# A change to a kernel

A Trainium2 kernel in raw Bass. Each change is traced through the code before it is run; then its result is given, and at the end why.

## The inputs

From the reference program:

~~~python
D_MODEL = 1024
BATCH = 1
SEQ = 512
DEPTH = 1
RET_HEADS = 4
RET_DK = 256
RET_DV = 512
RET_QK = RET_HEADS * RET_DK
RET_V = RET_HEADS * RET_DV
RET_CHUNK = 128
ROPE_BASE = 10000.0
LRU_WIDTH = 1536
LRU_BLOCKS = 8
LRU_BLOCK = LRU_WIDTH // LRU_BLOCKS
CONV_WIDTH = 4
LRU_C = 8.0
N_GROUPS = 4
EXPERTS_PER_GROUP = 8
N_EXPERTS = N_GROUPS * EXPERTS_PER_GROUP
TOP_K = 2
D_EXPERT = 512
MOE_ROWS = 128
IN_WIDTHS = (RET_QK, RET_QK, RET_V, RET_V, LRU_WIDTH, LRU_WIDTH, 2 * D_MODEL)
LN_EPS = 1e-5
DEEPNORM_ALPHA = (2.0 * DEPTH) ** 0.25
DEEPNORM_BETA = (8.0 * DEPTH) ** -0.25
kernel_name = 'hybrid_retention_rglru_hmoe_deepnorm'
~~~

The reference program's inputs, by name, type and shape:

~~~text
x: float32 [1, 512, 1024]
w_in: float32 [1, 1024, 11264]
b_merge: float32 [1, 2048]
conv_w: float32 [1, 4, 1536]
conv_b: float32 [1, 1536]
w_rg_r: float32 [1, 8, 192, 192]
b_rg_r: float32 [1, 1536]
w_rg_i: float32 [1, 8, 192, 192]
b_rg_i: float32 [1, 1536]
lru_lambda: float32 [1, 1536]
w_ret_o: float32 [1, 2048, 1024]
w_lru_o: float32 [1, 1536, 1024]
w_out: float32 [1, 1024, 1024]
ln1_g: float32 [1, 1024]
ln1_b: float32 [1, 1024]
w_group: float32 [1, 1024, 4]
b_group: float32 [1, 4]
w_exp_router: float32 [1, 1024, 32]
b_exp_router: float32 [1, 32]
w_e_gate: float32 [1, 32, 1024, 512]
w_e_up: float32 [1, 32, 1024, 512]
w_e_down: float32 [1, 32, 512, 1024]
ln2_g: float32 [1, 1024]
ln2_b: float32 [1, 1024]
~~~

## The kernel

This version passes the check below. Parts that the changes do not touch are left out, as marked.

~~~python
from contextlib import ExitStack
import numpy as np
import concourse.bass as bass
from concourse import mybir
F32 = mybir.dt.float32
F32R = mybir.dt.float32r
BF16 = mybir.dt.bfloat16
I32 = mybir.dt.int32
ALU = mybir.AluOpType
ACT = mybir.ActivationFunctionType
AX = mybir.AxisListType.X
ds = bass.ds
P = 128
TOKENS, D = 512, 1024
TT = TOKENS // P
KD = D // P
# ... lines 17 to 19 left out
GROUPS, PER_GROUP, EXPERTS, FE = 4, 8, 32, 512
# ... lines 21 to 28 left out
BLOCKS = TOKENS // ROWS
MAX_OVERFLOW = (2 * TOKENS) // ROWS - 1
# ... lines 31 to 33 left out
NEAR = 4
# ... lines 35 to 38 left out
V_CONV_W, V_CONV_B, V_BR, V_BI, V_LAM, V_MERGE, V_ROWS = 0, 48, 60, 72, 84, 96, 112
# ... lines 40 to 60 left out
        self.at = (base, i, per, ring)
# ... lines 62 to 70 left out
        self.eng, self.sem, self.done, self.more = eng, sem, 0, 0
# ... lines 72 to 74 left out
    def wait(self):
        self.eng.wait_ge(self.sem, self.done + self.more)
# ... lines 77 to 81 left out
def layer(nc, io, out):
    ctx = ExitStack()
    with ctx:
        BASE = 16896
        ctx.enter_context(nc.sbuf_tensor("fence", [P, 53000], F32))
        def at(name, kb, shape, dt=F32):
            return nc.alloc_sbuf_tensor_at(name, shape, dt, offset=BASE + int(kb * 1024))
        def sem(name):
            return ctx.enter_context(nc.semaphore(name))
        bank = ctx.enter_context(nc.psum_tensor("bank", [P, 8, 512], F32))
        xt_hi, xt_lo = at("xt_hi", 0, [P, KD, TOKENS], F32R), at("xt_lo", 16, [P, KD, TOKENS], F32R)
        raw = at("raw", 32, [P, RING, 1024])
        w_hi, w_lo = at("w_hi", 48, [P, RING, 1024], F32R), at("w_lo", 64, [P, RING, 1024], F32R)
        merge = at("merge", 80, [P, KD, TOKENS])
# ... lines 96 to 99 left out
        lru_hi, lru_lo = at("lru_hi", 96, [P, WT, TOKENS], F32R), at("lru_lo", 120, [P, WT, TOKENS], F32R)
        u_ext = at("u_ext", 144, [P, 3, TOKENS + 4])
        conv = at("conv", 151, [P, 3, TOKENS])
        conv_hi, conv_lo = at("conv_hi", 157, [P, 3, TOKENS], F32R), at("conv_lo", 163, [P, 3, TOKENS], F32R)
        gelu, gelu_odd = at("gelu", 169, [P, 3, TOKENS]), at("gelu_odd", 92, [P, 2, TOKENS])
        def gelu_at(b, j):
            return gelu_odd[:, j - 1, :] if b and j else gelu[:, j, :]
        r_t, i_t, s_t = at("r_t", 175, [P, 3, TOKENS]), at("i_t", 181, [P, 3, TOKENS]), at("s_t", 187, [P, 3, TOKENS])
        inv = at("inv", 193, [P, TOKENS])
        acc = at("acc", 96, [P, KD, TOKENS])
        p_hi, p_lo, p_f = at("p_hi", 112, [P, 1280], F32R), at("p_lo", 117, [P, 1280], F32R), at("p_f", 122, [P, 1280])
        ret_hi, ret_lo = at("ret_hi", 112, [P, 4, TOKENS], F32R), at("ret_lo", 120, [P, 4, TOKENS], F32R)
        qk_hi, qk_lo = at("qk_hi", 128, [P, 4, TOKENS], F32R), at("qk_lo", 136, [P, 4, TOKENS], F32R)
        v_hi, v_lo = at("v_hi", 144, [P, TT, DV], F32R), at("v_lo", 152, [P, TT, DV], F32R)
        normed = at("normed", 160, [P, TT, DV])
        gated = at("gated", 168, [P, 4, TOKENS])
        rope = at("rope", 176, [P, 2, TOKENS])
        decay = at("decay", 180, [P, HEADS, TOKENS])
        rope_a, rope_b = at("rope_a", 188, [P, TOKENS]), at("rope_b", 190, [P, TOKENS])
        rope_o = at("rope_o", 192, [P, 4, TOKENS])
        g_ret = at("g_ret", 176, [P, KD, TOKENS])
# ... lines 121 to 125 left out
        x2_t = at("x2_t", 192, [P, 2, D])
# ... lines 127 to 130 left out
        pick = at("pick", 132, [P, TOKENS], F32R)
# ... lines 132 to 134 left out
        iota_t = at("iota_t", 142, [P, TOKENS])
        pick_last = at("pick_last", 130, [P, TOKENS], F32R)
# ... lines 137 to 144 left out
        def small(name, cols, dt=F32, size=4):
            t = at(name, c[0], [P, cols], dt)
            c[0] += (cols * size + 31) // 32 * 32 / 1024
            return t
        ident = small("ident", P)
# ... lines 150 to 154 left out
        cur_v = cur[:, :].rearrange("p (b k j) -> p b k j", b=2, k=7)
        stats, mv = small("stats", 12 * TT), small("mv", 2)
        scale_v = small("scale_v", 3)
        wts = small("wts", 8)
        lists = small("lists", LIST_COLS, I32)
        cur_rate = small("cur_rate", 12)
        first_x, first_t, first_w = small("first_x", EXPERTS, I32), small("first_t", EXPERTS), small("first_w", EXPERTS)
        cur_t, cur_w = small("cur_t", 1), small("cur_w", 1)
        ovf_row = small("ovf_row", 2 * 16 + 1, I32)
        assert c[0] <= 207.4, c[0]
        rt_kb = [200.0]
        def rt(name, shape, dt=F32, size=4):
# ... lines 167 to 175 stand in the diff
        assert rt_kb[0] <= 204.25
        ids = at("ids", 136, [P, 2 * TT, 2 * EXPERTS])
        sel = at("sel", 203, [P, TT, ROWS])
        rows_0 = at("rows_0", 138, [P, D // 2])
        hot_r = at("hot_r", 130, [P, 2 * TT, ROWS])
        masked = at("masked", 132, [P, TT * 32])
        prod, mem = at("prod", 132, [P, 2 * TT, 32]), at("mem", 133, [P, 2 * TT, 32])
        over, over_r, over_s = at("over", 134, [P, OVER]), at("over_r", 135, [P, OVER]), at("over_s", 132, [P, OVER])
        mem_bf = at("mem_bf", 135, [P, TT * 32], BF16)
        ones_bf, tri_bf = at("ones_bf", 140, [P, P], BF16), at("tri_bf", 140.25, [P, P], BF16)
        iota_r, over_c = at("iota_r", 140.5, [P, ROWS]), at("over_c", 140.75, [P, OVER])
        addr_f, val_f = at("addr_f", 141.625, [P, 16]), at("val_f", 141.6875, [P, 8])
        part, ovf_col = at("part", 141.71875, [P, 1]), at("ovf_col", 141.75, [P, 1])
        x2_dram = nc.dram_tensor("x2_dram", [TOKENS, D], F32).ap()
# ... lines 190 to 195 left out
        lam_e, rate_ok, pads_ok = sem("lam_e"), sem("rate_ok"), sem("pads_ok")
        rg_in, rg_hi_ok, rg_split, rg_done = sem("rg_in"), sem("rg_hi_ok"), sem("rg_split"), sem("rg_done")
        cur_ok, u_out, conv_ok, conv_hi_ok, conv_split = sem("cur_ok"), sem("u_out"), sem("conv_ok"), sem("conv_hi_ok"), sem("conv_split")
        gelu_ok, gates_ok, tanh_ok, decay_ok, sqrt_ok, tail_ok, conv_read, lru_split = sem("gelu_ok"), sem("gates_ok"), sem("tanh_ok"), sem("decay_ok"), sem("sqrt_ok"), sem("tail_ok"), sem("conv_read"), sem("lru_split")
        grec_ok, lo_ok = sem("grec_ok"), sem("lo_ok")
        tables_in = sem("tables_in")
        roped, qk_hi_ok, qk_split = sem("roped"), sem("qk_hi_ok"), sem("qk_split")
        v_hi_ok, v_split = sem("v_hi_ok"), sem("v_split")
        scored, masked_ok, p_hi_ok, p_split, pv_ok = sem("scored"), sem("masked_ok"), sem("p_hi_ok"), sem("p_split"), sem("pv_ok")
        silu_ok, var_ok, std_ok, rstd_ok, normed_ok = sem("silu_ok"), sem("var_ok"), sem("std_ok"), sem("rstd_ok"), sem("normed_ok")
        turned, retf_ok, ret_hi_ok, ret_split, ret_out = sem("turned"), sem("retf_ok"), sem("ret_hi_ok"), sem("ret_split"), sem("ret_out")
        gret_ok, acc_ok, merged, mrg_hi_ok, mrg_split = sem("gret_ok"), sem("acc_ok"), sem("merged"), sem("mrg_hi_ok"), sem("mrg_split")
# ... lines 208 to 213 stand in the diff
        list_empty, exp_ok, members_ok, ranked, ovf_ok, ovf_turned, addr_ok = (sem(n) for n in ("list_empty", "exp_ok", "members_ok", "ranked", "ovf_ok", "ovf_turned", "addr_ok"))
        list_set, scattered, lists_in, idx_ok, ovf_ready, x2a_ok = (sem(n) for n in ("list_set", "scattered", "lists_in", "idx_ok", "ovf_ready", "x2a_ok"))
        hot_r_ok, ids_ok, ids_w_ok, first_built, first_idx = (sem(n) for n in ("hot_r_ok", "ids_ok", "ids_w_ok", "first_built", "first_idx"))
        sel_ok, xg_clear, picked, rows_ok, xe_rest = (sem(n) for n in ("sel_ok", "xg_clear", "picked", "rows_ok", "xe_rest"))
        first_ready = sem("first_ready")
        m_loaded = [sem(f"m_loaded{k}") for k in range(MRING)]
        m_done = sem("m_done")
        xg_in, xe_turned, xe_ok = sem("xg_in"), sem("xe_turned"), sem("xe_ok")
        m_silu, h_ok, h_turned, ht_ok = sem("m_silu"), sem("h_ok"), sem("h_turned"), sem("ht_ok")
        pick_ok, yhi_ok, ylo_ok, z_made, z_added = sem("pick_ok"), sem("yhi_ok"), sem("ylo_ok"), sem("z_made"), sem("z_added")
        ovf_in, cur_w_ok, marks = sem("ovf_in"), sem("cur_w_ok"), sem("marks")
        pe_marks, x_idx_set = sem("pe_marks"), sem("x_idx_set")
# ... lines 226 to 228 left out
        w_in = io["w_in"][0].rearrange("(k p) n -> p k n", p=P)
        w_lru = io["w_lru_o"][0].rearrange("(k p) n -> p k n", p=P)
        w_ret = io["w_ret_o"][0].rearrange("(k p) n -> p k n", p=P)
        w_out = io["w_out"][0].rearrange("(k p) n -> k p n", p=P)
        w_gate = io["w_e_gate"][0].rearrange("e (a p b) n -> p e a (b n)", p=P, b=NEAR)
        w_up = io["w_e_up"][0].rearrange("e (a p b) n -> p e a (b n)", p=P, b=NEAR)
        w_down = io["w_e_down"][0].rearrange("e (h p b) n -> p e h (b n)", p=P, b=2)
        x_view = io["x"][0].rearrange("(t p) d -> t p d", p=P)
        out_view = out[0].rearrange("(t p) d -> t p d", p=P)
        def row(v):
            return v.rearrange("a n -> (a n)").partition_broadcast(P)
        block = ctx.enter_context(nc.Block())
        @block.sync
        def _(sp):
# ... lines 243 to 250 left out
            for name, r, n in vectors:
                src = io[name][0]
                src = src.rearrange("k (t p) -> (k t) p", p=P) if name == "conv_w" else src.rearrange("(t p) -> t p", p=P)
                sp.dma_start(vec_rows[r:r + n, :], src).then_inc(vec_in, 16)
            def load_gates(s):
                sp.wait_ge(rg_split, s + 1)
                for g, w in enumerate((io["w_rg_r"][0], io["w_rg_i"][0])):
                    a = w[ds(2 * s, 1)].rearrange("a i o -> (a i) o")
                    b = w[ds(2 * s + 1, 1)].rearrange("a i o -> (a i) o")
                    for rows, part, block in ((slice(0, P), 0, a[0:128]), (slice(0, 64), 2, a[128:192])):
                        for dst, src in [(0, slice(0, BLOCK))] if g == 0 else [(BLOCK, slice(P, BLOCK)), (BLOCK + 64, slice(0, P))]:
                            sp.dma_start(rg_raw[rows, part, dst:dst + src.stop - src.start], block[:, src]).then_inc(rg_in, 16)
                    for rows, part, block in ((slice(64, P), 2, b[0:64]), (slice(0, P), 1, b[64:192])):
                        for dst, src in [(BLOCK, slice(0, BLOCK))] if g == 0 else [(0, slice(64, BLOCK)), (P, slice(0, 64))]:
# ... lines 265 to 287 left out
                for j in range(4):
                    load_cols(u.ahead(4 + j), h * DV + (OFF_G + P * j))
            def load_ret(h, u):
                for j in range(4):
                    rows = w_ret[:, ds(4 * h, 4), 256 * j:256 * j + 256] if not isinstance(h, int) else w_ret[:, 4 * h:4 * h + 4, 256 * j:256 * j + 256]
                    load(u.ahead(j), 1024, rows, 4)
            sp.wait_ge(lru_split, WT + 3)
            sp.wait_ge(conv_split, WT)
            sp.dma_start(rope[:, :, :], io["rope"].rearrange("a p n -> p a n")).then_inc(tables_in, 16)
            sp.dma_start(decay[:, :, :], io["decay"].rearrange("h p n -> p h n")).then_inc(tables_in, 16)
            sp.wait_ge(rg_done, 24 + 6)
            w_rt_v = w_rt[:, :].rearrange("p (k n) -> p k n", k=KD)
            for a in range(KD // NEAR):
# ... lines 301 to 308 stand in the diff
                load_qk(h + 1, Unit(U_HEAD, 8, h, 16))
                load_ret(h, Unit(U_HEAD, 12, h, 16))
            load_vg(HEADS - 1, Unit(U_LAST))
            for k in range(KD):
                load_cols(Unit(U_GRET, k), OFF_MERGE + P * k)
            load_ret(HEADS - 1, Unit(U_RET3))
            for k in range(KD):
                u = Unit(U_OUT, k)
                sp.wait_ge(split_done, u.n + 1)
                sp.dma_start(raw[:, u.slot, :], w_out[k]).then_inc(loaded[u.slot], 16)
            def load_x2(t):
                sp.wait_ge(units_done, U_RET3 + t + 1 + RING)
                sp.dma_start(x2[:, t, :], x_view[t]).then_inc(res_in, 16)
            for t in (0, 1):
                load_x2(t)
            sp.wait_ge(split_done, U_OUT + 6 + RING)
            sp.dma_start(ln1[:, 0, :], row(io["ln1_g"])).then_inc(ln1_in, 16)
            sp.wait_ge(qk_split, 4 * HEADS)
            sp.dma_start(ln1_b_in[:, :], row(io["ln1_b"])).then_inc(ln1_in, 16)
            for t in (2, 3):
                load_x2(t)
            def load_m(n, src):
                if n == 2:
                    sp.wait_ge(mrg_split, KD)
                if n == 6:
                    sp.wait_ge(split_done, U_END + RING)
                if n == 9:
                    sp.wait_ge(proj_ok, TT)
# ... lines 337 to 343 stand in the diff
                    sp.wait_ge(m_done, n + 1 - MRING)
                sp.dma_start(m_raw[n % MRING][:, :].rearrange("p (k n) -> p k n", k=src.shape[1]), src).then_inc(m_loaded[n % MRING], 16)
            def expert(w, e, k0, k1):
                return w[:, ds(e, 1), k0:k1, :].rearrange("p e k n -> p (e k) n")
            def load_gate_up(e):
                for half in range(2):
                    load_m(gu_unit(e) + 2 * half, expert(w_gate, e, half, half + 1))
                    load_m(gu_unit(e) + 2 * half + 1, expert(w_up, e, half, half + 1))
            def load_down(e):
                for half in range(2):
                    load_m(down_unit(e) + half, expert(w_down, e, half, half + 1))
            load_gate_up(0)
            for e in range(LAST):
# ... lines 357 to 360 left out
            sp.dma_start(ln2[:, 0, :], row(io["ln2_g"])).then_inc(ln2_in, 16)
            sp.dma_start(ln2[:, 1, :], row(io["ln2_b"])).then_inc(ln2_in, 16)
# ... lines 363 to 380 left out
            for t in range(TT):
# ... lines 382 to 384 left out
                else:
                    for half in range(2):
                        sp.wait_ge(f_ok, 2 * t + half + 1)
                        cols = slice(512 * half, 512 * half + 512)
                        sp.dma_start(out_view[t][:, cols], x2[:, t, cols]).then_inc(stored, 16)
            sp.wait_ge(stored, 16 * (TT + 1))
        @block.gpsimd
        def _(pool):
            steps = Steps(pool, pool_steps)
            pool.memset(ident[:, :], 0.0).then_inc(ident_ok, 1)
            pool.wait_ge(ident_ok, 1)
            pool.affine_select(out=ident[:, :], in_=ident[:, :], compare_op=ALU.not_equal, fill=1.0, base=0,
# ... lines 397 to 402 left out
            for k in range(KD):
# ... lines 404 to 406 left out
                pool.tensor_tensor(acc[:, k, :], acc[:, k, :], merge[:, k, :], ALU.add).then_inc(acc_ok, 1)
# ... lines 408 to 415 left out
            pool.iota(iota_t[:, :], pattern=[[1, TOKENS]], base=0, channel_multiplier=0, allow_small_or_imprecise_dtypes=True)
# ... lines 417 to 420 left out
            last_x = pool.to_reg(TOKENS - 1)
# ... lines 422 to 453 left out
        def _(act):
# ... lines 455 to 476 left out
            def tail_gates(s, b):
                def gate(dst, g, j, x, where, first):
                    act.wait_ge(rg_done, 6 * s + where + 6)
                    bias = cur_v[dst:dst + x.shape[0], b, 5 + g, j:j + 1]
                    ins = act.activation((r_t, i_t)[g][dst:dst + x.shape[0], j, :], x, ACT.Sigmoid, bias=bias)
# ... lines 482 to 504 left out
            def evict_u(s, b, j, u):
# ... lines 506 to 508 left out
                copy(u_ext[:, j, 3:3 + TOKENS], bank[:, j, :])
                act.activation(conv[:, j, :], bank[:, j, :], ACT.Identity, bias=cur_v[:, b, 4, j:j + 1],
# ... lines 511 to 543 left out
            def grec(k):
                done(Unit(U_GREC, k))
                act.activation(merge[:, k, :], bank[:, (4, 5, 2, 3)[k % 4], :], ACT.Sigmoid,
                               bias=vec[:, V_MERGE + KD + k:V_MERGE + KD + k + 1]).then_inc(grec_ok, 1)
# ... lines 548 to 577 left out
            def act_vg(h, u):
# ... lines 579 to 585 left out
                for k in range(TT):
                    w = TOKENS - k * P
# ... lines 588 to 596 left out
                for t in range(TT):
                    act.wait_ge(var_ok, 4 * h + t + 1)
                    act.activation(scale_v[:, 0:1], mv[:, 1:2], ACT.Sqrt).then_inc(std_ok, 1)
                    act.wait_ge(rstd_ok, 4 * h + t + 1)
                    act.activation(normed[:, t, :], bank[:, t, :], ACT.Identity, bias=scale_v[:, 2:3], scale=scale_v[:, 1:2]).then_inc(normed_ok, 1)
# ... lines 602 to 608 left out
            for k in range(KD):
# ... lines 610 to 613 left out
                act.activation(g_ret[:, k, :], bank[:, k % 4, :], ACT.Sigmoid, bias=vec[:, V_MERGE + k:V_MERGE + k + 1]).then_inc(gret_ok, 1)
# ... lines 615 to 623 left out
            nxt = U_RET3 + 3
            for j in range(4):
                for _ in range(3 if j == 0 else 2):
                    split_out_hi(nxt)
                    nxt += 1
                for k in (2 * j, 2 * j + 1):
                    act.wait_ge(merged, k + 1)
                    act.wait_ge(ret_split, 4 * HEADS + 4)
                    act.wait_ge(turned, 4 * HEADS + 4)
                    act.wait_ge(acc_ok, KD)
                    for side in range(2):
                        last = copy(mrg[side][:, :, 0, k, :], acc[:, k, 256 * side:256 * side + 256].rearrange("p (t n) -> p t n", t=2))
# ... lines 636 to 642 stand in the diff
                    act.wait_ge(routed, t - 1)
                if t == 0:
                    act.wait_ge(qk_split, 4 * HEADS)
                if t < TT - 1:
                    copy(x2_t[:, t % 2, :].rearrange("p (b n) -> p b n", b=2), bank[:, 4:6, :]).then_inc(x2t_ok, 1)
                else:
                    copy(x2_t[:, t % 2, 0:512], bank[:, 4, :]).then_inc(x2t_ok, 1)
            def order_rows(dst, given):
                for a in range(KD // NEAR):
                    cols = slice(P * NEAR * a, P * NEAR * (a + 1))
                    last = copy(stored_rows(dst[:, cols]), by_rows(given[:, cols]))
                return last
            act.wait_ge(ln1_in, 32)
            order_rows(ln1[:, 1, :], ln1_b_in).then_inc(ln1_ordered, 1)
            for t in range(TT):
                if t:
                    x2t_out(t - 1)
# ... lines 660 to 665 stand in the diff
                act.wait_ge(xe_turned, s + 1)
                copy(xe[:, :, :], bank_x[:, :, :]).then_inc(xe_ok, 1)
            def finished(n):
                act.wait_ge(m_done, n + 1)
            def gate_rows(n, s):
                finished(n + 3)
                act.wait_ge(h_turned, s)
                act.activation(h_rows[0:ROWS, :].rearrange("q (h b p) -> q h b p", b=2, p=P),
                               bank[0:ROWS, 0, :].rearrange("q (h p b) -> q h b p", b=2, p=P), ACT.Silu).then_inc(m_silu, 1)
            def ht_out(s, dst):
                act.wait_ge(h_turned, s + 1)
                copy(dst[:, :, :], bank_t[:, :, :]).then_inc(ht_ok, 1)
            def y_high(n, b, dst, w):
                finished(n + 1)
                act.activation(stored_rows(dst[:, :]), by_rows(bank[:, b, :]), ACT.Identity, scale=w).then_inc(yhi_ok, 1)
# ... lines 681 to 684 left out
            for half, ok in enumerate((xe_ok, xe_rest)):
                copy(xe[:, 4 * half:4 * half + 4, :], bank[:, 5, :].rearrange("p (k h n) -> p h k n", h=2, n=ROWS)[:, half, :, :]).then_inc(ok, 1)
# ... lines 687 to 715 left out
            act.activation(scale_v[:, 0:1], mv[:, 0:1], ACT.Sqrt).then_inc(f_std, 1)
            for t in range(TT):
                total, mean, squares, std = (stats[:, 12 * t + x:12 * t + x + 1] for x in range(4))
# ... lines 719 to 721 left out
                act.activation(scratch, z_end[t], ACT.Identity, accum_out=total).then_inc(f_sum, 1)
# ... lines 723 to 725 left out
                act.activation(scratch, z_end[t], ACT.Square, bias=mean, accum_out=squares).then_inc(f_squares, 1)
                act.wait_ge(f_squares, t + 1)
                act.activation(std, squares, ACT.Sqrt, bias=mv[:, 0:1], scale=1.0 / D).then_inc(f_std, 1)
        @block.vector
        def _(dve):
            step = Steps(dve, dve_steps)
            def tt(dst, a, b, op):
                return dve.tensor_tensor(dst, a, b, op)
            def sub(dst, a, b_r):
                return dve.tensor_tensor(dst, a, b_r.bitcast(F32), ALU.subtract)
# ... lines 736 to 764 left out
            tt(mag, lam, neg, ALU.max).then_inc(lam_e, 1)
            dve.wait_ge(lam_e, 2)
            step(dve.tensor_scalar(q, e, 2.0, None, ALU.add))
            step.wait()
            step(dve.reciprocal(s, q))
            step.wait()
            step(tt(s, s, e, ALU.mult))
            step.wait()
            step(tt(s2, s, s, ALU.mult))
            step.wait()
            step(dve.tensor_scalar(q, s2, 1.0 / 19, None, ALU.mult))
            for k in range(8, 0, -1):
                step.wait()
                step(dve.scalar_tensor_tensor(q, q, 1.0 / (2 * k + 1), s2, ALU.add, ALU.mult))
            step.wait()
            step(dve.scalar_tensor_tensor(q, q, 1.0, s, ALU.add, ALU.mult))
            step(dve.tensor_scalar(neg, neg, 0.0, 4.0, ALU.max, ALU.mult))
            step.wait()
            dve.scalar_tensor_tensor(rate[:, :], q, 8.0, neg, ALU.mult, ALU.add).then_inc(rate_ok, 1)
            dve.wait_ge(rate_ok, 1)
            def gated_input(s, j):
                dve.wait_ge(gates_ok, 6 * s + 2 * j + 2 + 6)
                tt(i_t[:, j, :], i_t[:, j, :], conv[:, j, :], ALU.mult).then_inc(conv_read, 1)
            def tail(s, b, j):
# ... lines 789 to 792 left out
                step(dve.scalar_tensor_tensor(sq, r, 1.0, sq, ALU.add, ALU.mult))
                step.wait()
                step(tt(iv, iv, sq, ALU.mult))
                step.wait()
                step(dve.tensor_tensor_scan(sq, r, iv, 0.0, ALU.mult, ALU.add))
                step.wait()
                dve.wait_ge(gelu_ok, 3 * s + j + 1 + 3)
                tt(sq, sq, gelu_at(b, j), ALU.mult).then_inc(tail_ok, 1)
            def lru_parts(s):
# ... lines 802 to 804 left out
                for j in range(3):
                    k = 3 * s + j
                    at_k = slice(k, k + 1) if isinstance(k, int) else ds(k, 1)
# ... lines 808 to 811 left out
            def conv_tile(s, b, j):
                dve.wait_ge(u_out, 3 * s + j + 1)
                for tap in (2, 1):
                    step(dve.scalar_tensor_tensor(conv[:, j, :], u_ext[:, j, tap:tap + TOKENS], cur_v[:, b, tap, j:j + 1],
                                                  conv[:, j, :], ALU.mult, ALU.add))
                    step.wait()
                dve.scalar_tensor_tensor(conv[:, j, :], u_ext[:, j, 0:TOKENS], cur_v[:, b, 0, j:j + 1],
                                         conv[:, j, :], ALU.mult, ALU.add).then_inc(conv_ok, 1)
# ... lines 820 to 877 left out
            with dve.Fori(0, 4) as i:
                for cc in range(2):
# ... lines 880 to 883 left out
                    tt(m, m, bank[:, cc, :], ALU.mult).then_inc(lo_ok, 1)
            def rotate(h, a):
                cos, sin = rope[:, 0, :], rope[:, 1, :]
                for x, (f, g, op) in enumerate(((cos, sin, ALU.subtract), (sin, cos, ALU.add))):
                    if not (isinstance(h, int) and h == 0 and a + x == 0):
                        dve.wait_ge(roped, 4 * h + a + x)
                    step(tt(rope_a[:, :], bank[:, a, :], f, ALU.mult))
                    step(tt(rope_b[:, :], bank[:, a + 1, :], g, ALU.mult))
                    step.wait()
                    tt(rope_o[:, a + x, :], rope_a[:, :], rope_b[:, :], op).then_inc(roped, 1)
# ... lines 894 to 897 left out
            def ret_turned(h):
                for j in range(4):
                    dve.wait_ge(turned, 4 * h + j + 1 + 4)
                    tt(gated[:, j, :], bank[:, 4 + j, :], gated[:, j, :], ALU.mult).then_inc(retf_ok, 1)
# ... lines 902 to 922 left out
            def dve_vg(h, u):
# ... lines 924 to 930 left out
                for k in range(TT):
                    spans.append((at_p, at_p + TOKENS - k * P))
                    at_p = spans[-1][1]
                for k, (a, b) in enumerate(spans):
                    dve.wait_ge(scored, 4 * h + k + 1 + 4)
                    tt(p_f[:, a:b], bank[:, k, 0:b - a], d[:, 0:b - a], ALU.mult).then_inc(masked_ok, 1)
# ... lines 937 to 944 left out
            def moments(parts, var, std, rstd, n):
# ... lines 946 to 949 left out
                step(dve.bn_aggr(mv[:, :], stats[:, 0:6 * len(parts)]))
                step.wait()
                dve.tensor_scalar(mv[:, 1:2], mv[:, 1:2], EPS, None, ALU.add).then_inc(var, 1)
                dve.wait_ge(std, n)
                step(dve.reciprocal(scale_v[:, 1:2], scale_v[:, 0:1]))
                step.wait()
                dve.scalar_tensor_tensor(scale_v[:, 2:3], mv[:, 0:1], -1.0, scale_v[:, 1:2], ALU.mult, ALU.mult).then_inc(rstd, 1)
# ... lines 957 to 960 left out
            with dve.Fori(0, HEADS - 1) as h:
# ... lines 962 to 964 left out
                for j in range(4):
# ... lines 966 to 968 left out
                    for k in (2 * j, 2 * j + 1):
                        dve.wait_ge(ret_out, 8 * h + k + 1)
                        tt(acc[:, k, :], acc[:, k, :], bank[:, 4 + k % 4, :], ALU.add).then_inc(ret_out, 1)
# ... lines 972 to 990 left out
            for j in range(4):
                for _ in range(3 if j == 0 else 2):
# ... lines 993 to 996 left out
                for k in pair:
                    dve.wait_ge(acc_ok, k + 1)
                    tt(g_ret[:, k, :], g_ret[:, k, :], bank[:, 4 + k % 4, :], ALU.mult).then_inc(ret_out, 1)
                for k in pair:
                    dve.wait_ge(ret_out, 8 * HEADS + k + 1)
                    tt(acc[:, k, :], acc[:, k, :], g_ret[:, k, :], ALU.add).then_inc(merged, 1)
                for k in pair:
                    dve.wait_ge(mrg_hi_ok, k + 1)
                    for side in range(2):
                        last = sub(mrg[side][:, :, 1, k, :], acc[:, k, 256 * side:256 * side + 256].rearrange("p (t n) -> p t n", t=2), mrg[side][:, :, 0, k, :])
                    last.then_inc(mrg_split, 1)
            dve.wait_ge(res_in, 16 * TT)
            dve.wait_ge(ln1_ordered, 1)
            def half_stats(t, half):
                step(dve.bn_stats(stats[:, 12 * t + 6 * half:12 * t + 6 * half + 6], x2[:, t, 512 * half:512 * half + 512]))
            def layer_norm(t, ln, mid, start, end, var, std, ok):
                step.wait()
                step(dve.bn_aggr(mv[:, :], stats[:, 12 * t:12 * t + 12]))
# ... lines 1015 to 1027 stand in the diff
                    n = TT * half + t + 1
                    dve.wait_ge(proj_ok, n)
                    z = x2[:, t, 512 * half:512 * half + 512]
                    dve.scalar_tensor_tensor(z, z, ALPHA, bank[:, t, :], ALU.mult, ALU.add).then_inc(z_ok, 1)
                    dve.wait_ge(z_ok, n)
                    half_stats(t, half)
                    if half:
                        mid = bank[:, t - 1:t + 1, :] if t else bank[:, 6:8, :]
                        layer_norm(t, ln1, mid, by_rows, stored_rows, x2_var, x2_std, x2_ok)
            dve.wait_ge(routed, TT - 2)
            dve.wait_ge(x2_turned, 2 * TT)
# ... lines 1039 to 1049 stand in the diff
                v3 = vals
                h3 = hot.rearrange("p (t n) -> p t n", t=TT)
                step(dve.tensor_reduce(best, v3, AX, ALU.max))
                step.wait()
                step(tt(h3, v3, wide(best, n), ALU.is_ge))
                step.wait()
                it = iota[:, :].unsqueeze(1).to_broadcast([P, TT, n])
                step(tt(h3, h3, it, ALU.mult))
                step.wait()
                step(dve.tensor_reduce(red[:, :], h3, AX, ALU.min))
                step.wait()
                step(tt(h3, it, wide(red[:, :], n), ALU.is_equal))
                step.wait()
            best_g, best_1, best_2 = res[:, 0:4], res[:, 4:8], res[:, 28:32]
            diff, exps = res[:, 8:12], res[:, 12:28]
            first_max(lg[:, :, 0:4], 4, iota_g, best_g, hot_g[:, :])
            step(tt(exps.rearrange("p (t n) -> p t n", t=TT), lg[:, :, 0:4], wide(best_g, 4), ALU.subtract))
            m4 = masked[:, :].rearrange("p (t g e) -> p t g e", t=TT, g=GROUPS)
            hg = hot_g[:, :].rearrange("p (t g) -> p t g", t=TT)
            def per_group(ap):
                return ap.unsqueeze(3).to_broadcast([P, TT, GROUPS, PER_GROUP])
            step(tt(m4, lg[:, :, 4:36].rearrange("p t (g e) -> p t g e", g=GROUPS), per_group(hg), ALU.mult))
            step.wait()
            e3 = e8[:, :].rearrange("p (t e) -> p t e", t=TT)
            step(dve.tensor_reduce(e3, m4.rearrange("p t g e -> p t e g"), AX, ALU.add))
            step.wait()
            first_max(e3, PER_GROUP, iota_e, best_1, hot_1[:, :])
            step(dve.scalar_tensor_tensor(e8[:, :], hot_1[:, :], -3.0e38, e8[:, :], ALU.mult, ALU.add))
            step.wait()
            first_max(e3, PER_GROUP, iota_e, best_2, hot_2[:, :])
            tt(diff, best_2, best_1, ALU.subtract).then_inc(exp_ok, 1)
            for k, hot in enumerate((hot_1, hot_2)):
                step(tt(mem[:, TT * k:TT * k + TT, :].rearrange("p t (g e) -> p t g e", g=GROUPS), per_group(hg),
                        hot[:, :].rearrange("p (t e) -> p t e", t=TT).unsqueeze(2).to_broadcast([P, TT, GROUPS, PER_GROUP]), ALU.mult))
            step.wait()
            mem_t = mem_bf[:, :].rearrange("p (t e) -> p t e", t=TT)
            tt(mem_t, mem[:, 0:TT, :], mem[:, TT:2 * TT, :], ALU.add).then_inc(members_ok, 1)
            def per_pick(ap, n):
                return ap.unsqueeze(2).to_broadcast([P, 2 * TT, n])
            tt(ids[:, :, 0:EXPERTS], mem[:, :, :], per_pick(val_f[:, :], 32), ALU.mult).then_inc(ids_ok, 1)
# ... lines 1090 to 1092 left out
            step(dve.scalar_tensor_tensor(place, ranks[:, :, 0], 1.0, mem_t[:, :, 0], ALU.add, ALU.mult))
            step.wait()
            for half in (slice(0, 2), slice(2, TT)):
                tt(sel[:, half, :], iota_t[:, 1:ROWS + 1].unsqueeze(1).to_broadcast([P, 2, ROWS]),
                   place[:, half].unsqueeze(2).to_broadcast([P, 2, ROWS]), ALU.is_equal).then_inc(sel_ok, 1)
            af = addr_f[:, :]
            exp_row = over_c[:, 0:32]
            for k in range(2):
                step(tt(prod[:, TT * k:TT * k + TT, :], mem[:, TT * k:TT * k + TT, :],
                        ranks, ALU.mult))
            step.wait()
            step(dve.tensor_reduce(af[:, 0:8], prod[:, :, :], AX, ALU.add))
            step.wait()
            tt(hot_r[:, :, :], iota_r[:, :].unsqueeze(1).to_broadcast([P, 2 * TT, ROWS]), per_pick(af[:, 0:8], ROWS), ALU.is_equal).then_inc(hot_r_ok, 1)
            dve.wait_ge(exp_ok, 2)
            step(dve.tensor_reduce(red[:, :], exps.rearrange("p (t n) -> p t n", t=TT), AX, ALU.add))
            step.wait()
            step(dve.scalar_tensor_tensor(red[:, :], diff, 1.0, red[:, :], ALU.add, ALU.mult))
            step.wait()
            step(dve.reciprocal(wts[:, 0:TT], red[:, :]))
            step.wait()
            step(tt(wts[:, TT:2 * TT], wts[:, 0:TT], diff, ALU.mult))
            step.wait()
            tt(ids[:, :, EXPERTS:2 * EXPERTS], mem[:, :, :], per_pick(wts[:, :], 32), ALU.mult).then_inc(ids_w_ok, 1)
            dve.wait_ge(first_built, 1)
            dve.tensor_scalar(first_x[0:ROWS, :], bank[0:ROWS, 3, 0:EXPERTS], float(NO_ROW), None, ALU.add).then_inc(first_idx, 1)
            step(dve.tensor_scalar(first_t[:, :], bank[:, 3, 0:EXPERTS], float(NO_ROW), None, ALU.add))
            dve.tensor_copy(first_w[:, :], bank[:, 3, EXPERTS:2 * EXPERTS]).then_inc(first_ready, 1)
            step(tt(prod[:, :, :], mem[:, :, :], exp_row.unsqueeze(1).to_broadcast([P, 2 * TT, 32]), ALU.mult))
            step.wait()
            step(dve.tensor_reduce(af[:, 8:16], prod[:, :, :], AX, ALU.add))
# ... lines 1124 to 1131 left out
            step(tt(si, in_blk, blk, ALU.add))
            step.wait()
            dve.scalar_tensor_tensor(addr[:, :], af[:, 8:16], -float(EXPERTS), si, ALU.add, ALU.add).then_inc(addr_ok, 1)
# ... lines 1135 to 1140 left out
            step(dve.tensor_tensor_scan(over_r[:, :], over[:, :], over_s[:, :], 0.0, ALU.add, ALU.add))
            step.wait()
            step(dve.tensor_copy(ovf_row[:, 32:33], over_r[:, OVER - 1:OVER]))
            step(tt(over_s[:, :], over_r[:, :], over[:, :], ALU.subtract))
# ... lines 1145 to 1147 left out
            step(tt(over_s[:, :], over_s[:, :], over_c[:, :], ALU.mult))
            step.wait()
            dve.tensor_reduce(ovf_col[:, :], over_s[:, :], AX, ALU.add).then_inc(ovf_ok, 1)
# ... lines 1151 to 1156 left out
            def gate_up_rows(s):
                dve.wait_ge(m_silu, s + 1)
                rows = h_rows[0:ROWS, :].rearrange("q (h b p) -> q h b p", b=2, p=P)
                tt(rows, bank[ROWS:P, 0, :].rearrange("q (h p b) -> q h b p", b=2, p=P), rows, ALU.mult).then_inc(h_ok, 1)
            def y_low(s, b, dst, high, w):
                dve.wait_ge(yhi_ok, s + 1)
                dve.scalar_tensor_tensor(stored_rows(dst[:, :]), by_rows(bank[:, b, :]), w, stored_rows(high[:, :].bitcast(F32)),
                                         ALU.mult, ALU.subtract).then_inc(ylo_ok, 1)
            def add_z(a, first=False, tiles=range(TT)):
                for t in tiles:
# ... lines 1167 to 1170 left out
                    tt(z, z, bank[:, 2:4, :] if t % 2 == 0 else bank[:, 6:8, :], ALU.add).then_inc(z_added, 1)
# ... lines 1172 to 1186 left out
            dve.memset(mv[:, 0:1], EPS).then_inc(eps_set, 1)
# ... lines 1188 to 1205 left out
            for t in range(TT):
                mean, std, std_inv = stats[:, 12 * t + 1:12 * t + 2], stats[:, 12 * t + 3:12 * t + 4], stats[:, 12 * t + 4:12 * t + 5]
                halves = [slice(512 * c_, 512 * c_ + 512) for c_ in range(2)]
                dve.wait_ge(f_std, t + 2)
                step(dve.reciprocal(std_inv, std))
                for c_, cols in enumerate(halves):
                    step(dve.scalar_tensor_tensor(x2[:, t, cols].rearrange("q (p b) -> q p b", b=NEAR), z_end[t][:, c_, :].rearrange("q (b p) -> q p b", b=NEAR),
                                                  mean, ln2[:, 0, cols].rearrange("q (p b) -> q p b", b=NEAR), ALU.add, ALU.mult))
                step.wait()
                for cols in halves:
                    dve.scalar_tensor_tensor(x2[:, t, cols], x2[:, t, cols], std_inv, ln2[:, 1, cols], ALU.mult, ALU.add).then_inc(f_ok, 1)
        @block.tensor
        def _(pe):
# ... lines 1219 to 1245 left out
            pe.transpose(bank[:, 7, 0:V_ROWS], vec_rows[0:V_ROWS, :], ident[0:V_ROWS, 0:V_ROWS]).then_inc(vec_turned, 1)
            for k in range(KD):
                for t in range(TT):
# ... lines 1249 to 1252 left out
                    last = pe.transpose(bank[:, k, P * t:P * t + P], x_rows[:, t, P * k:P * k + P], ident[:, :])
                last.then_inc(xt_turned, 1)
            pe.wait_ge(xt_split, 3)
            def rg_tiles(s):
# ... lines 1257 to 1266 left out
                def half_rows(banks, w_of):
                    for x, (w, c_) in enumerate(((rg_hi, conv_hi), (rg_hi, conv_lo), (rg_lo, conv_hi))):
                        for block, b in enumerate(banks):
                            side = slice(64 * block, 64 * block + 64)
                            last = pe.matmul(bank[:, b, :], w_of(w, side, block), c_[side, 1, :], start=False, stop=x == 2)
# ... lines 1272 to 1329 left out
            def turn(h):
                pe.wait_ge(normed_ok, 4 * h + 8)
                for j in range(4):
                    pe.wait_ge(silu_ok, 4 * h + j + 1)
                    for t in range(TT):
                        last = pe.transpose(bank[:, 4 + j, P * t:P * t + P], normed[:, t, P * j:P * j + P], ident[:, :])
                    last.then_inc(turned, 1)
            def pe_vg(h, u):
# ... lines 1338 to 1348 left out
                for c_ in range(TT):
                    q0 = P * c_
                    products(bank[:, c_, 0:TOKENS - q0], [(qk_hi[:, 2 + k, q0:q0 + P], qk_lo[:, 2 + k, q0:q0 + P],
                                                          qk_hi[:, k, q0:TOKENS], qk_lo[:, k, q0:TOKENS]) for k in range(2)]).then_inc(scored, 1)
# ... lines 1353 to 1372 left out
                             ret_hi[:, x, :], ret_lo[:, x, :]) for x in range(4)])
                    last.then_inc(units_done, 1)
            pe_qk(0, Unit(U_QK0))
            with pe.Fori(0, HEADS - 1) as h:
                pe_vg(h, Unit(U_HEAD, 0, h, 16))
                pe_qk(h + 1, Unit(U_HEAD, 8, h, 16), h)
                pe_ret(h, Unit(U_HEAD, 12, h, 16))
            pe_vg(HEADS - 1, Unit(U_LAST))
            for k in range(KD):
                if k == 4:
                    turn(HEADS - 1)
                pe.wait_ge(normed_ok, 4 * HEADS + 4 if k >= 3 else 4 * HEADS + k + 1)
                if k >= 4:
# ... lines 1386 to 1396 stand in the diff
            def router(t):
                pe.wait_ge(x2t_ok, t + 1)
                pe.wait_ge(router_in, 96)
# ... lines 1400 to 1406 stand in the diff
                for k in ks:
                    if half == 0 and t == 0:
                        pe.wait_ge(split_done, U_OUT + k + 1 + RING)
                        pe.wait_ge(mrg_split, k + 1)
                    last = products(bank[:, t, :], [
                        (mrg[t // 2][:, t % 2, 0, k, :], mrg[t // 2][:, t % 2, 1, k, :],
                         wo_hi[:, half, k, :], wo_lo[half][:, k, :])], k == 0, k == KD - 1)
                if ks[-1] == KD - 1:
                    last.then_inc(proj_ok, 1)
            pe.wait_ge(gret_ok, KD)
            for t in (0, 1):
                project(0, t, range(6))
            for t in (0, 1):
                project(0, t, range(6, KD))
            for t in (2, 3):
                project(0, t, range(KD))
            pe.wait_ge(ret_out, 8 * HEADS + 8)
            for t in range(TT):
                pe.wait_ge(z_ok, t + 1)
                project(1, t, range(KD))
                if t == 2:
# ... lines 1428 to 1441 stand in the diff
                dst = bank[:, 7, 32 * t:32 * t + 32]
                for k in range(min(t + 1, TT)):
                    last = pe.matmul(dst, tri_bf[:, :] if k == t else ones_bf[:, :], mem_bf[:, 32 * k:32 * k + 32],
                                     start=k == 0, stop=k == min(t, TT - 1))
            last.then_inc(ranked, 1)
            keep_warm(4)
            for t in range(TT):
                pe.wait_ge(sel_ok, 1 + t // 2)
                for h in range(2):
                    last = pe.matmul(bank[ROWS * h:ROWS * h + ROWS, 4, :], sel[:, t, :], x2[:, t, 512 * h:512 * h + 512],
                                     start=t == 0, stop=t == TT - 1)
            last.then_inc(picked, 1)
# ... lines 1454 to 1463 left out
            for k in range(NEAR):
                pe.wait_ge(rows_ok, 1 + k // 2)
                last = pe.transpose(bank[:, 5, P * k:P * k + P], rows_0[:, P * k:P * k + P], ident[:, :])
            last.then_inc(xe_turned, 1)
            lists_part(range(3, 2 * TT)).then_inc(first_built, 1)
            def turn_x(s):
# ... lines 1470 to 1472 left out
                for k in range(KD):
                    last = pe.transpose(bank_x[:, k, :], xg[0:ROWS, P * k:P * k + P], ident[0:ROWS, 0:ROWS])
# ... lines 1475 to 1496 left out
            def turn_h(s):
# ... lines 1498 to 1501 left out
                for k in range(FE // P):
                    last = pe.transpose(bank_t[:, k, :], h_rows[0:ROWS, P * k:P * k + P], ident[0:ROWS, 0:ROWS])
                last.then_inc(h_turned, 1)
            def down_half(half, h, b, w):
                for k in range(2):
                    for c_ in range(2):
                        last = pe.matmul(bank[ROWS * c_:ROWS * c_ + ROWS, b, :], h[:, 2 * half + k, :],
                                         w[:, D * k + 512 * c_:D * k + 512 * c_ + 512],
# ... lines 1510 to 1539 left out
            pe.transpose(bank[0:1, 7, 256:256 + P], ovf_col[:, :], ident[:, :]).then_inc(ovf_turned, 1)
# ... lines 1541 to 1560 left out
            def rows_so_far(t):
                for b in range(2):
                    last = pe.matmul(z_end[t][:, b, :], ident[:, :], x2[:, t, 512 * b:512 * b + 512], start=True, stop=False)
# ... lines 1564 to 1586 left out
            with pe.If(n_over > 0):
# ... lines 1588 to 1606 left out
                for t in range(TT):
                    for b in range(2):
                        last = pe.matmul(z_end[t][:, b, :], ident[:, :], x2[:, t, 512 * b:512 * b + 512], start=True, stop=True)
                    last.then_inc(z_redone, 1)
_INS = ['x', 'w_in', 'b_merge', 'conv_w', 'conv_b', 'w_rg_r', 'b_rg_r', 'w_rg_i', 'b_rg_i', 'lru_lambda', 'w_ret_o',
        'w_lru_o', 'w_out', 'ln1_g', 'ln1_b', 'w_group', 'b_group', 'w_exp_router', 'b_exp_router', 'w_e_gate',
        'w_e_up', 'w_e_down', 'ln2_g', 'ln2_b']
def _tables():
    half = DK // 2
    inv = np.float32(10000.0) ** (-np.arange(half, dtype=np.float32) / np.float32(half))
    ang = np.arange(TOKENS, dtype=np.float32)[None, :] * inv[:, None]
    rope = np.stack([np.cos(ang), np.sin(ang)]).astype(np.float32)
    log_g = np.log1p(-(2.0 ** (-5.0 - np.arange(HEADS))))
    diff = np.arange(TOKENS)[None, :] - np.arange(P)[:, None]
    decay = np.where(diff >= 0, np.exp(log_g[:, None, None] * np.maximum(diff, 0)), 0.0) * DK ** -0.5
    return rope, decay.astype(np.float32)
def kernel(**inputs):
# ... lines 1624 to 1626 left out
    arrays, io = {}, {}
    rope, decay = _tables()
    given = {n: inputs[n] for n in _INS}
    given.update(rope=rope, decay=decay)
    for name, value in given.items():
        a = np.ascontiguousarray(value)
        arrays[f"in_{name}_dram"] = a
        io[name] = nc.dram_tensor(f"in_{name}_dram", a.shape, mybir.dt.from_np(a.dtype), kind="ExternalInput").ap()
    out = nc.dram_tensor("out_0_dram", (1, TOKENS, D), F32, kind="ExternalOutput").ap()
    layer(nc, io, out)
    r = _run(nc, [arrays], core_ids=[0])
    return r.results[0]["out_0_dram"]
~~~

## The check

Each version is built for the chip and then run in the instruction-level simulator with its race detector on. The run must end, and the outputs must be finite and agree with the reference within bounds. A version can fail by a data race, a semaphore race, a deadlock, NaN or inf, wrong values, a read of memory that it has not written, or a refusal by the build. The simulator fills memory that was never written with NaN and refuses most reads of bytes that still belong to an earlier tile.

## Change 1, to the kernel above

~~~diff
--- before.py
+++ after.py
@@ -167,9 +167,9 @@
             t = at(name, rt_kb[0], [P, shape], dt)
             rt_kb[0] += (shape * size + 31) // 32 * 32 / 1024
             return t
-        logit = rt("logit", TT * 36)
         w_rt = rt("w_rt", KD * 36)
-        b_rt = rt("b_rt", 36)
+        b_rt = rt("b_rt", 1)
+        logit_t = at("logit_t", 138, [P, TOKENS])
         iota_g, iota_e = rt("iota_g", 4), rt("iota_e", 8)
         hot_g, hot_1, hot_2, e8 = rt("hot_g", 16), rt("hot_1", 32), rt("hot_2", 32), rt("e8", 32)
         slot_i, red, res = rt("slot_i", 32, I32), rt("red", 4), rt("res", 64)
@@ -208,6 +208,7 @@
         ln1_in, res_in = sem("ln1_in"), sem("res_in")
         ln1_ordered = sem("ln1_ordered")
         proj_ok, z_ok, x2_var, x2_std, x2_ok = (sem(n) for n in ("proj_ok", "z_ok", "x2_var", "x2_std", "x2_ok"))
+        biased = sem("biased")
         x2_turned, x2t_ok, x2t_rest, routed, x2_stored = (sem(n) for n in ("x2_turned", "x2t_ok", "x2t_rest", "routed", "x2_stored"))
         router_in, consts_ok = sem("router_in"), sem("consts_ok")
         dve_steps, pool_steps = sem("dve_steps"), sem("pool_steps")
@@ -301,8 +302,8 @@
                 ks, rows_a = slice(NEAR * a, NEAR * a + NEAR), slice(P * NEAR * a, P * NEAR * (a + 1))
                 sp.dma_start(w_rt_v[:, ks, 0:GROUPS], io["w_group"][0][rows_a].rearrange("(p b) n -> p b n", b=NEAR)).then_inc(router_in, 16)
                 sp.dma_start(w_rt_v[:, ks, GROUPS:36], io["w_exp_router"][0][rows_a].rearrange("(p b) n -> p b n", b=NEAR)).then_inc(router_in, 16)
-            sp.dma_start(b_rt[:, 0:GROUPS], row(io["b_group"])).then_inc(router_in, 16)
-            sp.dma_start(b_rt[:, GROUPS:36], row(io["b_exp_router"])).then_inc(router_in, 16)
+            sp.dma_start(b_rt[0:GROUPS, :], io["b_group"].rearrange("a n -> n a")).then_inc(router_in, 16)
+            sp.dma_start(b_rt[GROUPS:36, :], io["b_exp_router"].rearrange("a n -> n a")).then_inc(router_in, 16)
             load_qk(0, Unit(U_QK0))
             with sp.Fori(0, HEADS - 1) as h:
                 load_vg(h, Unit(U_HEAD, 0, h, 16))
@@ -337,7 +338,7 @@
                 if 13 <= n < 17:
                     sp.wait_ge(proj_ok, TT + n - 12)
                 if n == 19:
-                    sp.wait_ge(x2_ok, TT)
+                    sp.wait_ge(x2_ok, TT + 1)
                 if n == 20:
                     sp.wait_ge(routed, TT)
                 if n >= MRING:
@@ -636,7 +637,7 @@
                     last.then_inc(mrg_hi_ok, 1)
             assert nxt == U_END
             def x2t_out(t):
-                act.wait_ge(x2_ok, t + 1)
+                act.wait_ge(x2_ok, t + (1 if t < TT - 1 else 2))
                 act.dma_start(x2_dram[t * P:(t + 1) * P, :], x2[:, t, :]).then_inc(x2_stored, 16)
                 act.wait_ge(x2_turned, 2 * t + (2 if t < TT - 1 else 1))
                 if t >= 2:
@@ -660,6 +661,10 @@
                 act.wait_ge(x2_var, t + 1)
                 act.activation(scale_v[:, 0:1], mv[:, 1:2], ACT.Sqrt).then_inc(x2_std, 1)
             x2t_out(TT - 1)
+            act.wait_ge(router_in, 96)
+            for n, cols in ((TT - 1, slice(0, P * (TT - 1))), (TT, slice(P * (TT - 1), TOKENS))):
+                act.wait_ge(routed, n)
+                act.activation(logit_t[0:36, cols], bank[0:36, 6 + n // TT, cols], ACT.Identity, bias=b_rt[0:36, 0:1]).then_inc(biased, 1)
             act.wait_ge(exp_ok, 1)
             act.activation(res[:, 8:28], res[:, 8:28], ACT.Exp).then_inc(exp_ok, 1)
             def xe_out(s):
@@ -1015,13 +1020,16 @@
                 step.wait()
                 dve.tensor_scalar(mv[:, 1:2], mv[:, 1:2], EPS, None, ALU.add).then_inc(var, 1)
                 z, g = (v.rearrange("q (c n) -> q c n", c=2) for v in (x2[:, t, :], ln[:, 0, :]))
-                step(dve.scalar_tensor_tensor(mid, z, mv[:, 0:1], g, ALU.subtract, ALU.mult))
-                dve.wait_ge(std, t + 1)
-                step(dve.reciprocal(scale_v[:, 1:2], scale_v[:, 0:1]))
-                step.wait()
                 for c_ in range(2):
                     cols = slice(512 * c_, 512 * c_ + 512)
+                    step(dve.scalar_tensor_tensor(mid[:, c_, :], z[:, c_, :], mv[:, 0:1], g[:, c_, :], ALU.subtract, ALU.mult))
+                    if c_ == 0:
+                        dve.wait_ge(std, t + 1)
+                        step(dve.reciprocal(scale_v[:, 1:2], scale_v[:, 0:1]))
+                    step.wait()
                     last = dve.scalar_tensor_tensor(end(x2[:, t, cols]), start(mid[:, c_, :]), scale_v[:, 1:2], end(ln[:, 1, cols]), ALU.mult, ALU.add)
+                    if c_ == 0 and t == TT - 1:
+                        last.then_inc(ok, 1)
                 last.then_inc(ok, 1)
             for half in range(2):
                 for t in range(TT):
@@ -1039,11 +1047,8 @@
             dve.tensor_copy(x2_t[:, (TT - 1) % 2, 512:1024], bank[:, 5, :]).then_inc(x2t_rest, 1)
             dve.wait_ge(router_in, 96)
             dve.wait_ge(consts_ok, 1)
-            dve.wait_ge(routed, TT)
-            lg = logit[:, :].rearrange("p (t n) -> p t n", t=TT)
-            step(tt(lg, bank[:, 6, 0:TT * 36].rearrange("p (t n) -> p t n", t=TT),
-                    b_rt[:, :].unsqueeze(1).to_broadcast([P, TT, 36]), ALU.add))
-            step.wait()
+            dve.wait_ge(routed, TT + 1)
+            lg = bank[:, 4, 0:TT * 36].rearrange("p (t n) -> p t n", t=TT)
             def wide(ap, n):
                 return ap.unsqueeze(2).to_broadcast([P, TT, n])
             def first_max(vals, n, iota, best, hot):
@@ -1386,11 +1391,20 @@
                     pe.wait_ge(gret_ok, k - 3)
                 cols_unit(Unit(U_GRET, k), k % 4)
             pe_ret(HEADS - 1, Unit(U_RET3))
+            def keep_warm(n):
+                for _ in range(n):
+                    pe.matmul(bank[:, 0, 0:P], ident[:, :], ident[:, :], start=True, stop=True)
             def turn_x2(t):
-                pe.wait_ge(x2_ok, t + 1)
+                if t < TT - 1:
+                    pe.wait_ge(x2_ok, t + 1)
                 if t:
                     pe.wait_ge(x2t_ok, t)
                 for k in range(KD):
+                    if t == TT - 1 and k == 0:
+                        pe.wait_ge(x2_ok, TT)
+                    if t == TT - 1 and k == 4:
+                        keep_warm(4)
+                        pe.wait_ge(x2_ok, TT + 1)
                     last = pe.transpose(bank[:, 4 + k // 4, P * (k % 4):P * (k % 4) + P], x2[:, t, P * k:P * k + P], ident[:, :])
                     if k % 4 == 3:
                         last.then_inc(x2_turned, 1)
@@ -1400,7 +1414,7 @@
                 for k in range(KD):
                     if t == TT - 1 and k == 4:
                         pe.wait_ge(x2t_rest, 1)
-                    last = pe.matmul(bank[:, 6, 36 * t:36 * t + 36], x2_t[:, t % 2, P * k:P * k + P], w_rt[:, 36 * k:36 * k + 36],
+                    last = pe.matmul(bank[0:36, 6 + t // (TT - 1), P * t:P * t + P], w_rt[:, 36 * k:36 * k + 36], x2_t[:, t % 2, P * k:P * k + P],
                                      start=k == 0, stop=k == KD - 1)
                 last.then_inc(routed, 1)
             def project(half, t, ks):
@@ -1428,14 +1442,18 @@
                     router(0)
                 if t:
                     turn_x2(t - 1)
-            def keep_warm(n):
-                for _ in range(n):
-                    pe.matmul(bank[:, 0, 0:P], ident[:, :], ident[:, :], start=True, stop=True)
+            def turn_logits(t):
+                return pe.transpose(bank[:, 4, 36 * t:36 * t + 36], logit_t[0:36, P * t:P * t + P], ident[0:36, 0:36])
             router(1)
             router(2)
+            keep_warm(3)
             turn_x2(3)
-            keep_warm(4)
             router(3)
+            pe.wait_ge(biased, 1)
+            for t in range(TT - 1):
+                turn_logits(t)
+            pe.wait_ge(biased, 2)
+            turn_logits(TT - 1).then_inc(routed, 1)
             keep_warm(26)
             pe.wait_ge(members_ok, 1)
             for t in range(TT + 1):
~~~

### Trace

1. Hunks in order.
 - Buffers: `logit` (576 B) goes, `b_rt` shrinks to one column, `logit_t` [P,512] F32 appears at 138 KB, and the later `rt` buffers shift down.
 - Semaphore `biased` is added.
 - SP: the router biases are loaded down partitions 0:4 and 4:36. Load 19 waits for `x2_ok` TT+1.
 - ACT: `x2t_out(3)` waits for `x2_ok` 5. Two Identity activations move banks 6 and 7 into `logit_t`.
 - DVE `layer_norm`: the two halves are done in turn, with an extra `x2_ok` increment at t=3. `lg` now lies in bank 4, and the wait is `routed` 5.
 - PE: `keep_warm` is defined earlier, `turn_x2(3)` is split, `router` swaps operands, and `turn_logits` is added.

2. Space. `rt` starts at 200 KB. Before: 576+1152+160 B, then 32+32+64+128×3 (`iota_g` through `e8`), then 128+32+256, which is 2816 B in all and ends at 202.75. Now 1152+32+928 = 2112 B, ending at 202.0625. `sel` starts at 203, so nothing in `rt` reaches it. `w_rt` now begins at 200.0 instead of 200.5625. Its DMA sits behind `sp.wait_ge(rg_done, 24 + 6)` and `lru_split`. The early tenants of that stretch are in left-out lines; the new range lies wholly within the old `rt` range.

3. Does `logit_t`, 138 to 140 KB, hit something live? Printed neighbours: `ids` is 8×64×4 = 2048 B, 136 to 138; `ones_bf` starts at 140; `iota_t` at 142. `rows_0` holds exactly 138 to 140. It is filled from the gathered rows, whose matmuls wait for `sel_ok`; DVE gives that only after `routed` 5, which the last `turn_logits` raises, so all reads of `logit_t` are over by then. `qk_lo` (136 to 144) is read by the head scores, long before router(2) on the same PE queue, and ACT writes `logit_t` only after `routed` 3. Left-out buffers may also sit there; no printed line shows one.

4. Bias load. `row` uses "a n", so both sources are 2-D, and "a n -> n a" gives [4,1] and [32,1], matching `b_rt[0:4]` and `b_rt[4:36]`. Increments: two a-blocks × 2 + 2 = 6 DMAs, 96. ACT now reads `b_rt` and has its own `act.wait_ge(router_in, 96)`. Rows 36 and up are never read. Closed.

5. `layer_norm` at t=3. c_=0: write `mid[:,0]`, wait for std, reciprocal, `step.wait()`, write x2 columns 0:512. c_=1: subtract from `z[:, 1, :]`, columns 512:1024, wait, write those columns. Does the first final write destroy an input of the second subtraction? `by_rows` and `stored_rows` permute inside 512 columns, NEAR×P, so the halves are disjoint. The reciprocal remains in `scale_v[:,1:2]`. `mv` is rewritten only after a later `step.wait()` that covers the mid step. The same-engine reads after writes all have a wait between them, which the Trainium skill's Vector page requires, since it says the pipeline drain does not protect them.

6. `x2_ok` counts: 1, 2, 3 for t=0..2, then 4 and 5. Readers: PE at t=3 waits 4 at k=0 and 5 at k=4; transposes k=0..3 read columns 0:512 only. `x2t_out(3)` waits 3+2 = 5 before storing the whole tile. SP waits 5. For t<3 the waits remain t+1. Each matches. All increments are DVE's, in order.

7. Does the new PE traffic collide with the `mid` banks? `mid` at t=3 is banks 2 and 3. `keep_warm(3)` follows router(2), which waits for `x2t_ok` 3; that needs `x2_turned` 6, hence `x2_ok` 3, so the layer norm of t=2 (banks 1,2) and of t=1 (banks 0,1) are over. `keep_warm` writes bank 0, and the z update from bank 0 is older still. The `keep_warm(4)` inside `turn_x2(3)` also touches bank 0 only. Transposes k=0..3 go to bank 4 after `x2t_ok` 3, when ACT's copy from banks 4:6 is complete. While k=4..7 fill bank 5, ACT may read bank 4: different banks. Closed.

8. Router. Output is w_rt.T @ x2_t = [36,128], at `bank[0:36, 6 + t // 3, 128t:...]`: t=0,1,2 in bank 6 at 0, 128, 256; t=3 in bank 7 at 384. Each start clears written bits over the bank's touched quadrants, but the groups run one after another and each is finished before the next, and the data survives. The layer norm of t=0 used banks 6:8 as `mid`; router(0) stands behind `x2_ok` 1. The x2_t slots are unchanged: slot 1 is refilled at t=3 after `routed` 2.

9. ACT's two reads: n=3 gives bank 6, columns 0:384, after `routed` 3; n=4 gives bank 7, columns 384:512, after `routed` 4. The first may overlap router(3), which writes bank 7: no shared bank. The rows 0:36 and all columns are written. Bias `[36,1]` starts at partition 0, output is SBUF: legal operands.

10. `turn_logits`. Input [36,128], identity 36×36, output [128,36] in bank 4 at 36t; the last ends at column 144. Bank 4's former reader is ACT's copy for t=3, covered by `x2t_ok` 4 in router(3). `biased` 1 covers columns 0:384, `biased` 2 the last 128. Meanwhile ACT reads bank 7 and PE writes bank 4. The increment is on the last transpose; the TensorE page says matmuls complete in program order, so `routed` 5 covers all four.

11. DVE on `lg`. Two PSUM tensor inputs in one instruction would read the second as zeros, by the PSUM page. `tensor_reduce` has one input; `is_ge` pairs `lg` with `best` in SBUF; `exps` pairs it with `best_g`; `m4` pairs it with `hot_g`. One PSUM input each. The consumers use a [P,4,36] view of 144 columns, the same layout as before. During these reads PE runs `keep_warm(26)` in bank 0 and then waits for `members_ok`; bank 4 is next written by the `sel` matmuls after `sel_ok`, later than every `lg` read. Bank 7's ranks come after `members_ok`, later than ACT's read, since `biased` 2 precedes `routed` 5.

12. Cycle check. ACT: `x2_ok` 5, `x2_turned` 7, `routed` 2, then its copy, then `routed` 3 and 4. PE: router(3) needs ACT's copy and DVE's `x2t_rest`; DVE's needs are `routed` 2 and `x2_turned` 8, both earlier on PE. PE then waits `biased` 1, which needs `routed` 3; `biased` 2 needs `routed` 4, given by router(3). DVE waits for 5 last. ACT's Exp waits for DVE's `exp_ok` 1, after `biased` is given. No cycle. SP load 20 still waits `routed` 4, meaning router(3) has read its x2_t slot.

13. Values: the same products and k order in fp32, the same bias, and the transposes carry each value through an identity. `keep_warm` is defined before its first call.

14. Forecast: a pass. The riskiest new access is DVE reading `lg` from bank 4, which `dve.wait_ge(routed, TT + 1)` closes, with `router(3)`'s `x2t_ok` wait guarding the overwrite. What remains is the placement at 138 KB and at 200 KB against buffers in left-out lines.

Verdict before the run: it passes the check (chance of passing: 86 in 100).

### Result

The version passed the check. It also gave the right result on a Trainium2 chip.

## Why change 1 passed

A near version failed with a data race:

~~~text
PsumBankConflict: PSUM bank conflict (core 0): PE WRITE(bank) and the earlier Activation READ(bank) both use PSUM bank 6, partitions 0-31, and nothing orders them: the earlier instruction is Activation instruction #420 and engine PE is only synchronized with Activation instructions through #419.
Prior Instruction I-2288 : ACT Activation wait:S[routed]>=3 out=[dt.float32@logit_t_156_set:[[512, 36], [1, 384]]] in=[dt.float32@bank_set+3072:[[4096, 36], [1, 384]], dt.float32@b_rt_155_set:[[1, 36], [1, 1]], 1, 0] func=ActivationFunctionType.Identity  update:S[biased]++1
[cut]
~~~

From that version to this one:

~~~diff
--- before.py
+++ after.py
@@ -665,5 +665,5 @@
             for n, cols in ((TT - 1, slice(0, P * (TT - 1))), (TT, slice(P * (TT - 1), TOKENS))):
                 act.wait_ge(routed, n)
-                act.activation(logit_t[0:36, cols], bank[0:36, 6, cols], ACT.Identity, bias=b_rt[0:36, 0:1]).then_inc(biased, 1)
+                act.activation(logit_t[0:36, cols], bank[0:36, 6 + n // TT, cols], ACT.Identity, bias=b_rt[0:36, 0:1]).then_inc(biased, 1)
             act.wait_ge(exp_ok, 1)
             act.activation(res[:, 8:28], res[:, 8:28], ACT.Exp).then_inc(exp_ok, 1)
@@ -1415,5 +1415,5 @@
                     if t == TT - 1 and k == 4:
                         pe.wait_ge(x2t_rest, 1)
-                    last = pe.matmul(bank[0:36, 6, P * t:P * t + P], w_rt[:, 36 * k:36 * k + 36], x2_t[:, t % 2, P * k:P * k + P],
+                    last = pe.matmul(bank[0:36, 6 + t // (TT - 1), P * t:P * t + P], w_rt[:, 36 * k:36 * k + 36], x2_t[:, t % 2, P * k:P * k + P],
                                      start=k == 0, stop=k == KD - 1)
                 last.then_inc(routed, 1)
~~~

The easiest place to break is ACT's first bias pass. It starts on `act.wait_ge(routed, n)` with n = 3, while PE has no wait on `biased` before `router(3)`. The two may run at once, so they must not share a PSUM bank. The matmul output `bank[0:36, 6 + t // (TT - 1), P * t:P * t + P]` gives 6 for t = 0, 1, 2 and 7 for t = 3. The read `bank[0:36, 6 + n // TT, cols]` gives 6 for n = 3 and 7 for n = 4, the second behind `routed` 4.

In the near version both lines used bank 6. Its message names ACT #420, waiting `routed`>=3 and reading 384 columns at offset 3072 = 6 × 512, against a PE write to bank 6, partitions 0-31. The PE instruction is not named; it is likely a `router(3)` matmul, at columns 384 to 511. Disjoint columns did not help: the PSUM page counts a conflict by bank and 32-partition quadrant, and the message reports it so.

PE's later write to bank 7, the ranks, stands behind `pe.wait_ge(biased, 2)` and `members_ok`.

The trace in hindsight. The forecast was right. Step 9 decided it: read of bank 6 beside `router(3)` in bank 7, "no shared bank", with step 8 giving the bank numbers. Recounted and standing: 2816 and 2112 B, `x2_ok` 4 and 5, `x2_turned` 7 and 8, 96 for `router_in`, 144 columns. 

Step 3 is incomplete: `lru_lo`, at 120 with the next buffer at 144, also covers 138; it is an early tenant, and the race-free run settles it. Step 14 ranks the `lg` read as riskiest, while the near run broke at step 9's place. The doubts about left-out buffers at 138 and 200 KB rested on unseen lines; the simulator run settles them for the checker, and the separate chip run gave the right result.

To carry over. When a PSUM reader is moved to start after only some of the matmul groups in a bank, check that the groups still to come write another bank (or quadrant) or wait for that reader; separate columns of the same bank are not enough.
